# A change to a kernel

A Trainium2 kernel in raw Bass. Each change is traced through the code before it is run; then its result is given, and at the end why.

## The inputs

From the reference program:

~~~python
D_MODEL = 1024
BATCH = 1
SEQ = 512
DEPTH = 2
GRID_W = 64
CTX_LEN = 256
HEAD_DIM = 64
A_HEADS = D_MODEL // 128
A_KV_HEADS = A_HEADS // 4
A_GROUP = A_HEADS // A_KV_HEADS
B_HEADS = D_MODEL // 256
B_VDIM = 2 * HEAD_DIM
A_WIDTH = A_HEADS * HEAD_DIM
B_WIDTH = B_HEADS * B_VDIM
D_MIX = A_WIDTH + B_WIDTH
A_Q = A_HEADS * HEAD_DIM
A_KV = A_KV_HEADS * HEAD_DIM
B_QK = B_HEADS * 2 * HEAD_DIM
B_V = B_HEADS * B_VDIM
COL_SIZES = (A_Q, A_KV, A_KV, B_QK, B_QK, B_V)
D_IN = sum(COL_SIZES)
D_FF = ((8 * D_MODEL // 3 + 127) // 128) * 128
CONV_W = 3
Q_BLOCK = 128
ROPE_THETA = 10000.0
EPS = 1e-6
kernel_name = "hybrid_gqa_diffattn_convffn_dit"
_drawn_inputs = setup_inputs
def setup_inputs(seed: int = 0) -> dict:
    key = jax.random.key(seed)
    ks = jax.random.split(key, 24)
    f32 = jnp.float32
    nrm = lambda k, shape, s: jax.random.normal(k, shape, f32) * s
    return {
        "x": nrm(ks[0], (BATCH, SEQ, D_MODEL), 1.0),
        "c": nrm(ks[1], (BATCH, D_MODEL), 1.0),
        "ctx": nrm(ks[2], (BATCH, CTX_LEN, D_MODEL), 1.0),
        "c_ctx": nrm(ks[3], (D_MODEL,), 1.0),
        "w_ada": nrm(ks[4], (DEPTH, D_MODEL, 6 * D_MODEL), 0.3 * D_MODEL ** -0.5),
        "b_ada": nrm(ks[5], (DEPTH, 6 * D_MODEL), 0.02),
        "g_attn": 1.0 + nrm(ks[6], (DEPTH, D_MODEL), 0.02),
        "w_in": nrm(ks[7], (DEPTH, D_MODEL, D_IN), D_MODEL ** -0.5),
        "g_qa": 1.0 + nrm(ks[8], (DEPTH, HEAD_DIM), 0.02),
        "g_ka": 1.0 + nrm(ks[9], (DEPTH, HEAD_DIM), 0.02),
        "lam_q1": nrm(ks[10], (DEPTH, HEAD_DIM), 0.1),
        "lam_k1": nrm(ks[11], (DEPTH, HEAD_DIM), 0.1),
        "lam_q2": nrm(ks[12], (DEPTH, HEAD_DIM), 0.1),
        "lam_k2": nrm(ks[13], (DEPTH, HEAD_DIM), 0.1),
        "g_sub": 1.0 + nrm(ks[14], (DEPTH, B_VDIM), 0.02),
        "w_o": nrm(ks[15], (DEPTH, D_MIX, D_MODEL), D_MIX ** -0.5),
        "g_ffn": 1.0 + nrm(ks[16], (DEPTH, D_MODEL), 0.02),
        "w_up": nrm(ks[17], (DEPTH, D_MODEL, 2 * D_FF), D_MODEL ** -0.5),
        "conv_w": nrm(ks[18], (DEPTH, CONV_W, 2 * D_FF), CONV_W ** -0.5),
        "conv_b": nrm(ks[19], (DEPTH, 2 * D_FF), 0.02),
        "w_down": nrm(ks[20], (DEPTH, D_FF, D_MODEL), D_FF ** -0.5),
        "g_final": 1.0 + nrm(ks[21], (D_MODEL,), 0.02),
    }
def setup_inputs(seed=0):
    import zlib
    import numpy as np
    out = dict(_drawn_inputs(seed))
    spreads = {}
    factors = {'g_attn': 8.0,
     'g_qa': 8.0,
     'g_ka': 8.0,
     'lam_q1': 8.0,
     'lam_k1': 8.0,
     'lam_q2': 4.483,
     'lam_k2': 3.747,
     'g_sub': 8.0,
     'g_ffn': 8.0,
     'conv_b': 8.0,
     'g_final': 2.742}
    for name, (base, spread) in spreads.items():
        noise = np.random.default_rng([zlib.crc32(name.encode()), seed]).standard_normal(out[name].shape)
        drawn = base * np.exp(spread * noise) if base else spread * noise
        out[name] = __import__('jax').numpy.asarray(drawn.astype(out[name].dtype))
    for name, factor in factors.items():
        out[name] = (out[name] * factor).astype(out[name].dtype)
    return out
~~~

## The kernel

This version passes the check below. Parts that the changes do not touch are left out, as marked.

~~~python
import math
from contextlib import ExitStack
import concourse.bass as bass
from concourse import mybir
D = 1024
DEPTH = 2
SEQ, CTX = 512, 256
TOK = SEQ + CTX
GRID_W = 64
P = 128
HD = 64
KT = D // P
# ... lines 13 to 23 left out
LAYER_UNITS = IN_TILES + KT + 2 * FF_TILES + len(PARTS) * KT
N_UNITS = DEPTH * LAYER_UNITS
RAW, RING = 2, 4
# ... lines 27 to 40 left out
TAIL = 4
# ... lines 42 to 45 left out
FIRST_OUT = [4, 2]
# ... lines 47 to 63 left out
def unit0(l):
    return l * LAYER_UNITS
def in_unit(l, u):
    return unit0(l) + u
def wo_unit(l):
    return unit0(l) + IN_TILES
def half_unit(l, d, second):
    return wo_unit(l) + (RING + d // 2 if second else (d - FIRST_OUT[l]) // 2 % RING)
def part_tiles(l):
    return range(FIRST_OUT[l], KT)
def up_unit(l, part):
    return wo_unit(l) + KT + sum(2 * n + KT for n in PARTS[:part])
def down_unit(l, part):
    return up_unit(l, part) + 2 * PARTS[part]
# ... lines 78 to 97 left out
def mixing_plan(l, counts):
# ... lines 99 to 113 left out
    for n, it in enumerate(items):
# ... lines 115 to 123 left out
    units = [dict(u=u, c=in_unit(l, u), what=unit_kind(u), groups=unit_groups(l, u), banks=unit_banks(u))
             for u in range(IN_TILES)]
# ... lines 126 to 181 left out
        before = rope_free.get(u < 12)
# ... lines 183 to 197 left out
    def weights(c):
        u = c - RING - unit0(l)
# ... lines 200 to 208 left out
    for u in range(B_TILE):
        y = units[u]
        project(y)
        weights(unit0(l) + u + RING)
# ... lines 213 to 266 left out
    def b_unit(u):
        y = units[u]
        project(y)
        weights(unit0(l) + u + RING)
# ... lines 271 to 278 left out
    def home(y):
# ... lines 280 to 282 left out
        elif b == 1:
# ... lines 284 to 406 left out
    for it in items:
# ... lines 408 to 433 left out
    for d in part_tiles(l):
        u = half_unit(l, d, False) - wo_unit(l)
# ... lines 436 to 440 left out
        if d % 2:
            c = wo_unit(l) + RING + u
            wh = op("ACT", "WH", 1.06, 700 + d, [x["last"]], c=c, P=x["last"])
            wl = op("POOL", "WL", 2.45, 700 + d, [wh], c=c, WH=wh)
            if l == 0:
                op("SP", "LU", .1, 0, [wl], c=c + RAW)
# ... lines 447 to 454 left out
    for d in range(1, FIRST_OUT[l], 2):
        unit_job[half_unit(l, d, False) - wo_unit(l)] = n_part[0] + d + 1
# ... lines 457 to 497 left out
def backbone(nc, x_in, cc_in, small_in, lam_in, tab_in, sel_in, first_in, ada_in, w_in, out, x_spill, c_spill):
# ... lines 499 to 572 left out
    part_o = place("part_o", [P, KT - min(FIRST_OUT), TOK], f32, R_H)
# ... lines 574 to 578 left out
    w_raw = place("w_raw", [P, RAW, UNIT], f32, R_W)
# ... lines 580 to 622 left out
    with ctx:
# ... lines 624 to 644 left out
        w_lo_done = sem("w_lo_done")
# ... lines 646 to 735 left out
        def wait_unit(e, c, i=0):
# ... lines 737 to 739 left out
            elif r < IN_TILES + RING:
                e.wait_ge(part_done, parts_before(l) + plans[l]["unit_job"][r - IN_TILES])
            elif r < IN_TILES + KT:
                wait_tile(e, wo_unit(l) + 2 * (r - IN_TILES - RING) + 1)
# ... lines 744 to 747 left out
        def parts_before(l):
            return sum(p["parts"] + FIRST_OUT[p["l"]] for p in plans[:l])
# ... lines 750 to 776 left out
        def squares_base(j):
            return 0 if j == 0 else KT + (KT + TAIL) * (j - 1)
# ... lines 779 to 786 left out
        def tile_out(l, c, g):
            t0, t1 = token_groups(l)[g]
            if l == DEPTH - 1 and c - up_unit(l, 0) < RING - 1:
# ... lines 790 to 807 left out
        def _(sp):
            def load_unit(c, i=0, first=False):
                if not first:
                    sp.wait_ge(w_lo_done, 4 * i + (c - RAW + 1))
                sp.dma_start(w_raw[:, c % RAW, :], w_in[4 * i + c, :, :]).then_inc(w_loaded[c % RAW], 16)
# ... lines 813 to 819 left out
            def units(a, b):
                for c, n, turns in unit_runs(a, b):
                    if turns > 1:
                        with sp.Fori(0, turns) as i:
                            for j in range(n):
                                load_unit(c + j, i)
                    else:
                        for j in range(n):
                            load_unit(c + j)
# ... lines 829 to 832 left out
            for g in range(n_first):
                if g == n_first - 2:
                    for n in range(RAW):
# ... lines 836 to 840 left out
            for n in range(RAW, RING):
# ... lines 842 to 858 left out
            units(2 * RING, wo_unit(0) + RING + RAW)
# ... lines 860 to 874 left out
            next_unit = wo_unit(0) + RING + RAW + (KT - FIRST_OUT[0]) // 2
            n = MID_EARLY
            for ahead in (MID_EARLY + MID_LATE[0] + MID_SLOTS, MID_EARLY + sum(MID_LATE[:2]) + MID_SLOTS, MID_END - MID_ADA):
                while n < min(ahead, MID_END - MID_ADA):
                    load_mid(n)
                    n += 1
                load_unit(next_unit)
                next_unit += 1
            sp.wait_ge(pv_done, plans[0]["items"][-1]["V"][-1]["no"])
            sp.dma_start(c_bc[:, :, :], c_spill).then_inc(c_loaded, 16)
            for c in range(next_unit, up_unit(0, 0) + RING):
                load_unit(c)
            a = 5 * KT
            for part, n in enumerate(PARTS):
                u = up_unit(0, part) + RING
                with sp.Fori(0, n // 2) as i:
                    for j in (0, 2):
                        for unit in (u + j, u + j + 1):
                            load_unit(unit, i)
                        per_pair = ADA_PER_PAIR[part]
                        for tile in range(a + j // 2 * per_pair, a + (j // 2 + 1) * per_pair):
                            load_ada(tile, i, turn=2 * per_pair)
                a += n * ADA_PER_PAIR[part]
                u = down_unit(0, part) + RING
                for j in range(KT):
                    load_unit(u + j)
                    if j < ADA_IN_DOWN[part]:
                        load_ada(a)
                        a += 1
            assert a == DEPTH * N_ADA
            u = unit0(1) + RING
            units(u, u + RAW)
            load_sel(1)
            units(u + RAW, N_UNITS)
        @block.gpsimd
        def _(pool):
            def split_unit(c, i=0):
                pool.wait_ge(w_hi_done, 4 * i + (c + 1))
                nc.gpsimd.tensor_tensor(w_lo[:, c % RING, :], w_raw[:, c % RAW, :],
                                        w_hi[:, c % RING, :].bitcast(f32), ALU.subtract).then_inc(w_lo_done, 1)
            def units(a, b):
                for c, n, turns in unit_runs(a, b):
                    if turns > 1:
                        with pool.Fori(0, turns) as i:
                            for j in range(n):
                                split_unit(c + j, i)
                    else:
                        for j in range(n):
                            split_unit(c + j)
            def mixing(plan):
                for x in plan["order"]["POOL"]:
                    if x["kind"] == "WL":
                        split_unit(x["c"])
                    elif x["kind"] == "R1":
                        y = x["y"]
                        home = y["u"] >= 12
                        pool.wait_ge(proj_copied, y["EV"][0]["no"])
                        if x["before"]:
                            pool.wait_ge(roped_done, x["before"]["no"])
                        elif y["temps"]:
                            for done in scores_done:
                                pool.wait_ge(done, y["temps"]["no"])
                        nc.gpsimd.tensor_tensor(straight[home][:, :], raw_of(y)[:, 0:SEQ], tabs[:, 0, :], ALU.mult) \
                            .then_inc(straight_done, 1)
                    elif x["kind"] == "R2":
                        y = x["y"]
                        home = y["u"] >= 12
                        pool.wait_ge(swapped_done, y["SH"]["no"])
                        nc.gpsimd.tensor_tensor(swapped[home][:, :], swapped[home][:, :], tabs[:, 1, :], ALU.mult) \
                            .then_inc(swapped_scaled, 1)
                    else:
                        it = x["it"]
                        k = it["k1"] - it["k0"]
                        pool.wait_ge(recip_done, x["RC"]["no"])
                        buf = p_sb[:, it["slots"][x["lane"]], 0:k]
                        r = x["r"]
                        nc.gpsimd.tensor_tensor(buf, buf, ri[:, r:r + 1].broadcast_to([P, k]),
                                                ALU.mult).then_inc(scaled_done, 1)
            pool.wait_ge(w_lo_done, RAW)
            for n in range(RAW, RING):
# ... lines 955 to 964 stand in the diff
                for k, (bank, col) in enumerate(pieces):
                    r = n_r[:, cols + k:cols + k + 1].broadcast_to([P, P])
                    pe.wait_ge(scales_done, stat_index(s) + 1)
                    nc.tensor.matmul(ps[:, bank, col:col + P], r, ident, start=True, stop=True).then_inc(spread_done, 1)
            def first_norm_stats():
                pe.wait_ge(sqsum_done, KT)
                for t in range(n_tiles(norms[0])):
                    mm = nc.tensor.matmul(ps[:, 5, t:t + 1], sqsum[:, t * P:(t + 1) * P], ones[:, 0:1],
                                          start=True, stop=True)
                mm.then_inc(ss_done, 1)
            def first_norm_spread():
                spread_stats(("norm", 0, 0), 0, [(6 + t // 4, (t % 4) * P) for t in range(n_tiles(norms[0]))])
            def part_stats(j, i):
                _, t0, t1 = parts_of(j)[i]
                bank = stats_at(j, i)
                pe.wait_ge(sqsum_done, squares_base(j) + KT + i * TAIL)
                for n, t in enumerate(range(t0, t1, P)):
                    mm = nc.tensor.matmul(ps[:, bank, n:n + 1], sqsum[:, t:t + P], ones[:, 0:1],
                                          start=True, stop=True)
                mm.then_inc(ss_done, 1)
            def part_spread(j, i):
                _, t0, t1 = parts_of(j)[i]
                spread_stats(("norm", j, i), t0 // P, [(spread_at(j, i), n * P) for n in range((t1 - t0) // P)])
            def tail_units(c, kn, moving, j):
                l = (j - 1) // 2
                for i, (g, t0, t1) in enumerate(parts_of(j)):
                    for n in range(TAIL):
                        if i == 0:
                            pe.wait_ge(w_lo_done, (c + n if moving else half_unit(l, KT - TAIL + n, True)) + 1)
                            pe.wait_ge(bank_read, evac_index(c + n) - 3)
                        for k in range(kn):
                            if moving:
                                w = ((c + n) % RING, slice(k * P, (k + 1) * P))
                                lhs = (w_hi[:, w[0], w[1]], w_lo[:, w[0], w[1]])
                                rhs = (moving[0][:, k, t0:t1], moving[1][:, k, t0:t1])
                            else:
                                lhs, rhs = half_weights(l, KT - TAIL + n, k, True), half_output(k, True, t0, t1)
                            mm = three(ps[:, bank_of(c + n) + i, 0:t1 - t0], lhs, rhs, k == 0, k == kn - 1)
                        mm.then_inc(unit_done if i else tail_done, 1)
                        if i == 1 and n == 0:
                            part_stats(j, 0)
                        if i == 1 and n == 1:
                            part_spread(j, 0)
            def three(out, lhs, rhs, first, last):
                (lh, ll), (rh, rl_) = lhs, rhs
                nc.tensor.matmul(out, lh, rh, start=first, stop=False)
                nc.tensor.matmul(out, lh, rl_, start=False, stop=False)
                return nc.tensor.matmul(out, ll, rh, start=False, stop=last)
            def first_tiles(l):
                units = plans[l]["units"][:FIRST_TILES]
                for y in units:
                    pe.wait_ge(w_lo_done, y["c"] + 1)
                if l > 0:
                    for i, (g, t0, t1) in enumerate(parts_of(2 * l)):
                        if i == 1:
                            pe.wait_ge(bank_read, evac_index(units[0]["c"] - 1) + 1)
                        for k in range(KT):
                            pe.wait_ge(h_lo_done, h_no(2 * l, k, i) + 1)
                            for y in units:
                                w = (y["c"] % RING, slice(k * P, (k + 1) * P))
                                mm = three(ps[:, y["banks"][g], 0:t1 - t0], (w_hi[:, w[0], w[1]], w_lo[:, w[0], w[1]]),
                                           (h_hi[:, k, t0:t1], h_lo[:, k, t0:t1]), k == 0, k == KT - 1)
                                if k == KT - 1:
                                    mm.then_inc(proj_done, 1)
                            if i == 0 and k == STATS_AT:
                                part_stats(2 * l, 1)
                            if i == 0 and k == SPREAD_AT:
                                part_spread(2 * l, 1)
                    return
                for k in range(KT):
                    pe.wait_ge(h_lo_done, h_no(0, k, 1) + 1)
                    for y in units:
                        for g, (t0, t1) in enumerate(y["groups"]):
                            w = (y["c"] % RING, slice(k * P, (k + 1) * P))
                            mm = three(ps[:, y["banks"][g], 0:t1 - t0], (w_hi[:, w[0], w[1]], w_lo[:, w[0], w[1]]),
                                       (h_hi[:, k, t0:t1], h_lo[:, k, t0:t1]), k == 0, k == KT - 1)
                            if k == KT - 1:
                                mm.then_inc(proj_done, 1)
            def mixing(plan):
                l, units = plan["l"], plan["units"]
# ... lines 1045 to 1052 left out
                def project(x):
                    y, g = x["y"], x["g"]
                    t0, t1 = y["groups"][g]
                    if x["start"]:
                        pe.wait_ge(w_lo_done, y["c"] + 1)
# ... lines 1058 to 1158 left out
                def output_early(x):
# ... lines 1160 to 1162 left out
                    if x["first"]:
                        pe.wait_ge(w_lo_done, c + 1)
# ... lines 1165 to 1173 left out
                for x in plan["order"]["PE"]:
                    if x["kind"] == "WA":
                        output_early(x)
                    elif x["kind"] == "P":
                        project(x)
                    elif x["kind"] == "ST":
                        head_squares(x)
                    elif x["kind"] == "SP":
                        head_factors(x)
                    elif x["kind"] == "VT":
                        turn_values(x)
                    elif x["kind"] == "S":
                        scores(x)
                    elif x["kind"] == "T":
# ... lines 1188 to 1190 left out
            def sub_stats(l):
# ... lines 1192 to 1201 left out
                for b in range(B_HEADS):
# ... lines 1203 to 1205 left out
                    if FIRST_OUT[l] > 2:
                        output_part(l, 2, False, [b])
                if FIRST_OUT[l] > 2:
                    pe.wait_ge(o_normed, sub_sq[l] + B_HEADS)
                    output_part(l, 3, False)
            def output_part(l, d, second, ks=range(PART_A)):
                groups = token_groups(l)
                c = half_unit(l, d, second)
                pe.wait_ge(w_lo_done, c + 1)
                for k in ks:
# ... lines 1216 to 1219 left out
                    for g, (t0, t1) in enumerate(groups):
                        mm = three(ps[:, bank_of(wo_unit(l) + d) + g, 0:t1 - t0], half_weights(l, d, k, second),
                                   half_output(k, second, t0, t1), k == 0 and (not second or d >= FIRST_OUT[l]),
# ... lines 1223 to 1233 left out
            def feature_unit(c, i, groups, kn, moving, wait_bank):
                pe.wait_ge(w_lo_done, 4 * i + (c + 1))
# ... lines 1236 to 1244 left out
            def first_units(c, n, norm):
                for j in range(n):
                    pe.wait_ge(w_lo_done, c + j + 1)
                    pe.wait_ge(tail_read, TAIL * (norm - 1) + j + 1)
# ... lines 1249 to 1293 left out
            def down_start(c, groups, n, pair_end):
                for ks in (range(n - 2), range(n - 2, n)):
                    pe.wait_ge(a_lo_done, pair_end - n + ks[-1] + 1)
                    for j in range(2):
                        if ks[0] == 0:
                            pe.wait_ge(w_lo_done, c + j + 1)
# ... lines 1300 to 1309 left out
            for l in range(DEPTH):
# ... lines 1311 to 1317 left out
                first = wo_unit(l)
                for d in range(KT - TAIL):
                    output_part(l, d, True)
                tail_units(first + KT - TAIL, PART_A, None, 2 * l + 1)
                for part, n in enumerate(PARTS):
                    turns, c = n // 2, up_unit(l, part)
# ... lines 1324 to 1334 left out
                    for j in range(2, KT - TAIL if last else KT):
                        feature_unit(c + j, 0, groups, n, (a_hi, a_lo), True)
                    if last:
                        tail_units(c + KT - TAIL, n, (a_hi, a_lo), 2 * l + 2)
# ... lines 1339 to 1342 left out
        def _(act):
            A = nc.scalar.activation
            step = Steps(act, act_step)
            def unit_hi(c, i=0):
                if c >= RING:
                    wait_unit(act, c - RING, i)
                act.wait_ge(w_loaded[c % RAW], 32 * i + 16 * (c // RAW + 1))
                A(w_hi[:, c % RING, :], w_raw[:, c % RAW, :], ACT.Copy).then_inc(w_hi_done, 1)
# ... lines 1351 to 1383 left out
            def first_norm_hi():
# ... lines 1385 to 1387 left out
                for n in range(RAW):
# ... lines 1389 to 1395 left out
                for n in range(RAW, RING):
# ... lines 1397 to 1400 left out
            def tail_hi(c, j):
                final = j == len(norms) - 1
                def unit_and_square(n):
                    if c + n + RING < N_UNITS and j % 2 == 0:
                        unit_hi(c + n + RING)
                    if j % 2 and n % 2:
                        unit_hi(c + KT - TAIL + RAW + n // 2)
                    act.wait_ge(bank_read, evac_index(c + n) + 1)
                    square_part(j, 1, n)
                for n in range(TAIL):
                    act.wait_ge(tail_read, TAIL * (j - 1) + n + 1)
# ... lines 1412 to 1417 left out
                for n in range(2, TAIL):
                    if not final:
# ... lines 1420 to 1422 left out
                if not final:
                    for k in range(2 * (TAIL - 2), KT):
                        part_hi(j, 0, k)
                part_sd(j, 1)
                if not final:
# ... lines 1428 to 1435 left out
            def square_part(j, i, n):
                _, t0, t1 = parts_of(j)[i]
                d = KT - TAIL + n
                square_x(d, j, t0, t1, squares_base(j) + d + i * TAIL)
            def mixing(plan):
                l, units = plan["l"], plan["units"]
                groups = token_groups(l)
                def evacuate(x):
# ... lines 1444 to 1454 left out
                    elif y["u"] >= B_TILE:
# ... lines 1456 to 1500 left out
                def exponentials(x):
# ... lines 1502 to 1510 left out
                    else:
# ... lines 1512 to 1515 left out
                        elif it["n"] == 1:
# ... lines 1517 to 1522 left out
                def turned_hi(x):
# ... lines 1524 to 1528 left out
                    elif l == 0:
# ... lines 1530 to 1532 left out
                def output(x):
# ... lines 1534 to 1539 left out
                    else:
                        if it["j"] < 2:
                            act.wait_ge(roped_done, units[11]["AD"]["no"])
                        elif it["j"] == 2:
# ... lines 1544 to 1554 left out
                def part_out_copy(x):
# ... lines 1556 to 1561 left out
                    A(part_o[:, d - FIRST_OUT[l], t0:t1], ps[:, 7, 0:t1 - t0], ACT.Identity, bias=zero[:, :],
                      scale=mod[:, x["g"], gate:gate + 1]).then_inc(part_copied, 1)
                for x in plan["order"]["ACT"]:
# ... lines 1565 to 1567 left out
                    elif kind == "OH":
                        early_hi(x)
                    elif kind == "EA":
                        part_out_copy(x)
                    elif kind == "SD":
# ... lines 1573 to 1575 left out
                    elif kind == "EV":
                        evacuate(x)
                    elif kind == "SQ":
                        square(x)
                    elif kind == "HI":
                        high(x)
                    elif kind == "VH":
                        values_hi(x)
                    elif kind == "EX":
                        exponentials(x)
                    elif kind == "HT":
# ... lines 1587 to 1606 left out
            for l in range(DEPTH):
# ... lines 1608 to 1629 left out
                for c in range(wo_unit(l) + RING + (KT - FIRST_OUT[l]) // 2, wo_unit(l) + RING + KT // 2 - (FIRST_OUT[l] > 2)):
# ... lines 1631 to 1634 left out
                if FIRST_OUT[l] > 2:
                    unit_hi(wo_unit(l) + 2 * RING - 1)
                for d in range(KT - TAIL):
                    act.wait_ge(bank_read, evac_index(wo_unit(l) + d) + 1)
                    square_x(d, 2 * l + 1, 0, T, squares_base(2 * l + 1) + d)
                    if d % 2:
                        unit_hi(up_unit(l, 0) + d // 2)
                tail_hi(wo_unit(l) + KT - TAIL, 2 * l + 1)
                for part, n in enumerate(PARTS):
                    pair0 = l * FF_TILES + sum(PARTS[:part])
                    A(act_scrap[:, :], sm[:, 0:1], ACT.Silu)
                    def pairs(i, s=0, part=part, pair0=pair0, groups=groups, T=T, l=l):
                        for half in range(2 * s, 2 * s + 2):
                            for gv, buf in enumerate((conv_g, conv_v)):
                                c = up_unit(l, part) + 2 * half + gv
# ... lines 1650 to 1658 left out
                            act.wait_ge(bank_read, 4 * i + (evac_index(up_unit(l, part) + 2 * half) + 1))
# ... lines 1660 to 1669 left out
                    for d in range(KT - TAIL if last_part else KT):
                        c = down_unit(l, part) + d
                        if c + RING < N_UNITS:
# ... lines 1673 to 1676 left out
                tail_hi(down_unit(l, len(PARTS) - 1) + KT - TAIL, 2 * l + 2)
# ... lines 1678 to 1685 left out
        def _(dve):
# ... lines 1687 to 1722 left out
            def split_unit(c):
                dve.wait_ge(w_hi_done, c + 1)
                V.tensor_tensor(w_lo[:, c % RING, :], w_raw[:, c % RAW, :], w_hi[:, c % RING, :].bitcast(f32),
                                ALU.subtract).then_inc(w_lo_done, 1)
# ... lines 1727 to 1747 left out
            def first_units_lo():
                for c in range(RAW):
                    dve.wait_ge(w_hi_done, c + 1)
                    V.tensor_tensor(w_lo[:, c, :], w_raw[:, c, :], w_hi[:, c, :].bitcast(f32), ALU.subtract) \
                        .then_inc(w_lo_done, 1)
            def norm_gains(gs, scale_at, gain, streams=2):
                for s in range(streams):
                    step(V.scalar_tensor_tensor(gs[:, s, :], mod[:, s, scale_at:scale_at + KT], 1.0,
                                                sm[:, gain:gain + KT], ALU.add, ALU.mult))
            def stats_scales(s, at, cols):
                dve.wait_ge(sd_done, stat_index(s) + 1)
                V.reciprocal(n_r[:, at:at + cols], n_sd[:, at:at + cols]).then_inc(scales_done, 1)
            def add_squares(d, t0, t1, n):
                dve.wait_ge(sq_done, n + 1)
                if d > 0:
                    dve.wait_ge(sqsum_done, n)
                    V.tensor_tensor(sqsum[:, t0:t1], sqsum[:, t0:t1], sqt[:, n % 2, t0:t1], ALU.add).then_inc(sqsum_done, 1)
                else:
                    V.tensor_copy(sqsum[:, t0:t1], sqt[:, n % 2, t0:t1]).then_inc(sqsum_done, 1)
            def add_part(j, i, n):
                _, t0, t1 = parts_of(j)[i]
                d = KT - TAIL + n
                add_squares(d, t0, t1, squares_base(j) + d + i * TAIL)
            def part_scales(j, i):
                _, t0, t1 = parts_of(j)[i]
                stats_scales(("norm", j, i), t0 // P, (t1 - t0) // P)
            def part_spread_wait(j, i):
                s = ("norm", j, i)
                dve.wait_ge(spread_done, stat_base(s) + stat_tiles(s))
            def part_scaled(j, i, k):
                g, t0, t1 = parts_of(j)[i]
                if j == len(norms) - 1:
                    scale, dst, done = sm[:, S_GFIN + k:S_GFIN + k + 1], y_sb[:, k, t0:t1], y_done
                else:
                    gs = gs1 if j % 2 == 0 else gs2
                    scale, dst, done = gs[:, g, k:k + 1], ht[:, k % 2, t0:t1], ht_done
                    if k >= 2:
                        dve.wait_ge(h_lo_done, h_no(j, k - 2, i) + 1)
                V.scalar_tensor_tensor(dst, x_sb[:, k, t0:t1], scale, ps[:, spread_at(j, i), 0:t1 - t0],
                                       ALU.mult, ALU.mult).then_inc(done, 1)
            def part_lo(j, i, k):
                g, t0, t1 = parts_of(j)[i]
                l = j // 2
                sh = 0 if j % 2 == 0 else 3 * KT
                dve.wait_ge(h_hi_done, h_no(j, k, i) + 1)
                V.scalar_tensor_tensor(h_lo[:, k, t0:t1], ht[:, k % 2, t0:t1], mod[:, g, l * N_ADA + sh + k:l * N_ADA + sh + k + 1],
                                       h_hi[:, k, t0:t1].bitcast(f32), ALU.add, ALU.subtract).then_inc(h_lo_done, 1)
            def first_norm():
                s = ("norm", 0, 0)
                first_pieces_lo(0)
                stats_scales(s, 0, n_tiles(norms[0]))
                first_pieces_lo(1)
                first_units_lo()
                first_pieces_lo(2)
                first_pieces_lo(3)
                first_modulation()
                dve.wait_ge(spread_done, stat_base(s) + stat_tiles(s))
                for k in range(KT):
                    for i in range(2):
                        part_scaled(0, i, k)
                    if k >= 1:
                        for i in range(2):
                            part_lo(0, i, k - 1)
                for i in range(2):
                    part_lo(0, i, KT - 1)
            def tail(c, gate, j):
                l = (j - 1) // 2
                final = j == len(norms) - 1
                def update_part(i, n):
                    g, t0, t1 = parts_of(j)[i]
                    d = KT - TAIL + n
                    if i == 0:
                        dve.wait_ge(tail_done, TAIL * (j - 1) + n + 1)
                    else:
                        wait_tile(dve, c + n)
                    xs = x_sb[:, d, t0:t1]
                    V.scalar_tensor_tensor(xs, ps[:, bank_of(c + n) + i, 0:t1 - t0],
                                           mod[:, g, l * N_ADA + gate + d:l * N_ADA + gate + d + 1],
                                           xs, ALU.mult, ALU.add).then_inc(bank_read if i else tail_read, 1)
                update_part(0, 0)
                for n in range(1, TAIL):
                    update_part(0, n)
                    add_part(j, 0, n - 1)
                add_part(j, 0, TAIL - 1)
                update_part(1, 0)
# ... lines 1833 to 1839 stand in the diff
                        part_scaled(j, 0, k)
                        if k in (2, 5):
                            update_part(1, 2 + k // 3)
                        if k in (3, 6):
# ... lines 1844 to 1849 stand in the diff
                        if k in (1, 3):
                            update_part(1, 2 + k // 2)
                        if k in (2, 4):
# ... lines 1853 to 1858 stand in the diff
                    part_scaled(j, 1, k)
                    if not final:
# ... lines 1861 to 1866 stand in the diff
                    y = x["y"]
                    dve.wait_ge(proj_copied, y["EV"][0]["no"])
                    if x["before"]:
                        dve.wait_ge(roped_done, x["before"]["no"])
                    elif y["temps"]:
                        for done in scores_done:
                            dve.wait_ge(done, y["temps"]["no"])
                    V.stream_shuffle(swapped[y["u"] >= 12][:, :], raw_of(y)[:, 0:SEQ],
                                     list(range(16, 32)) + list(range(16))).then_inc(swapped_done, 1)
                def roped(x):
                    y = x["y"]
                    home = y["u"] >= 12
                    dve.wait_ge(straight_done, y["R1"]["no"])
                    dve.wait_ge(swapped_scaled, y["R2"]["no"])
                    V.tensor_tensor(raw_of(y)[:, 0:SEQ], straight[home][:, :], swapped[home][:, :], ALU.add) \
                        .then_inc(roped_done, 1)
                def normed(x):
                    y = x["y"]
                    dve.wait_ge(head_spread, y["SP"]["no"])
                    dve.wait_ge(roped_done, y["AD"]["no"])
                    dve.wait_ge(proj_copied, y["EV"][-1]["no"])
                    for g, (t0, t1) in enumerate(y["groups"]):
                        ins = V.tensor_tensor(raw_of(y)[:, t0:t1], raw_of(y)[:, t0:t1],
                                              ps[:, y["SP"]["banks"][g], 0:t1 - t0], ALU.mult)
                    ins.then_inc(head_normed, 1)
                def low(x):
                    y = x["y"]
                    n = y["width"]
                    hi, lo = halves_of(y)
                    dve.wait_ge(qk_hi_done, y["HI"]["no"])
                    V.tensor_tensor(lo[:, 0:n], raw_of(y)[:, 0:n], hi[:, 0:n].bitcast(f32), ALU.subtract) \
                        .then_inc(qk_lo_done, 1)
                def values_lo(x):
                    y = x["y"]
                    k0, k1 = x["k0"], x["k1"]
                    dve.wait_ge(v_hi_done, x["VH"]["no"])
                    src = ps[:, x["bank"], 0:(k1 - k0) * P]
                    if y["u"] < B_TILE:
                        hi, lo = va[:, k0:k1, :, 0, :], va[:, k0:k1, :, 1, :]
                        src = src.rearrange("p (k m d) -> p k m d", m=2, d=HD)
                    else:
                        b = (y["u"] - B_TILE) // 3
                        hi, lo = vb_hi[b][:, k0:k1, :], vb_lo[b][:, k0:k1, :]
                        src = src.rearrange("p (k d) -> p k d", d=P)
                    V.tensor_tensor(lo, src, hi.bitcast(f32), ALU.subtract).then_inc(v_lo_done, 1)
                def maximum(x):
                    m, sid, it = x["m"], x["sid"], x["it"]
                    k = it["k1"] - it["k0"]
                    dve.wait_ge(scores_done[m], x["S"]["no"])
                    src = ps[:, 2 * m:2 * m + 2, :].rearrange("p a b -> p (a b)")[:, 0:k]
                    V.tensor_reduce(nb[:, sid % 8:sid % 8 + 1], src, AX.X, ALU.max, negate=True).then_inc(bias_done, 1)
                def reciprocal(x):
                    sid = x["sid"]
                    dve.wait_ge(exp_done, x["EX"]["no"])
                    if x["before"]:
                        dve.wait_ge(scaled_done, x["before"]["no"])
                    V.reciprocal(ri[:, sid % 8:sid % 8 + 1], rs[:, sid % 8:sid % 8 + 1]).then_inc(recip_done, 1)
                def combine(x):
                    it, sid = x["it"], x["sid"]
                    k = it["k1"] - it["k0"]
                    c = slice(sid % 8, sid % 8 + 1)
                    dve.wait_ge(recip_done, x["RC"]["no"])
                    dve.wait_ge(exp_done, x["S"]["EX"][0]["no"])
                    step(V.tensor_scalar(rl[:, c], ri[:, c], nlam[:, l:l + 1], sum_col(it, x["S"]["qt"]), ALU.mult, ALU.mult))
                    buf = p_sb[:, it["slots"][x["lane"]], 0:k]
                    V.scalar_tensor_tensor(buf, ptmp[x["tmp"]][:, 0:k], rl[:, c], buf, ALU.mult, ALU.add) \
                        .then_inc(probs_done, 1)
                def turned_lo(x):
                    tid, n = x["tid"], x["it"]["cols"]
                    hi, lo = pt_hi[tid % TURNS], pt_lo[tid % TURNS]
                    dve.wait_ge(pt_hi_done, x["HT"]["no"])
                    V.tensor_tensor(lo[:, 0:n], ps[:, 4 + tid % TURNS, 0:n], hi[:, 0:n].bitcast(f32), ALU.subtract) \
                        .then_inc(pt_lo_done, 1)
                def output_add(x):
                    it, n = x["it"], x["it"]["cols"]
                    dve.wait_ge(o_copied, it["OC"]["no"])
                    r = slice(HD * (it["j"] % 2), HD * (it["j"] % 2) + HD)
                    dst = o_sb[r, it["j"] // 2:it["j"] // 2 + 3:2, it["t0"]:it["t1"]]
                    V.tensor_tensor(dst, ps[HD:P, 6, 0:n].rearrange("p (m t) -> p m t", m=2), dst, ALU.add) \
                        .then_inc(o_added, 1)
# ... lines 1947 to 1953 left out
                for x in plan["order"]["DVE"]:
# ... lines 1955 to 1959 left out
                    elif kind == "gate":
                        add_bias(2 * KT, 3 * KT)
                        V.memset(act_scrap[:, :], 0.0).then_inc(gate_ready, 1)
                    elif kind == "OL":
                        early_lo(x)
                    elif kind == "AS":
                        ada_stream(x["c"], x["s"])
                    elif kind == "SR":
                        dve.wait_ge(head_sd_done, plan["SD"]["no"])
                        V.reciprocal(head_r[:, :], head_r[:, :]).then_inc(head_r_done, 1)
                    elif kind == "SH":
                        swap(x)
                    elif kind == "AD":
                        roped(x)
                    elif kind == "FM":
                        normed(x)
                    elif kind == "LO":
                        low(x)
                    elif kind == "VL":
                        values_lo(x)
                    elif kind == "MX":
                        maximum(x)
                    elif kind == "RC":
                        reciprocal(x)
                    elif kind == "CB":
                        combine(x)
                    elif kind == "LOT":
# ... lines 1987 to 2013 left out
            for l in range(DEPTH):
# ... lines 2015 to 2050 left out
                if l == 0:
                    split_unit(wo_unit(l) + 2 * RING - 2)
# ... lines 2053 to 2055 left out
                for d in part_tiles(l):
                    V.tensor_tensor(x_sb[:, d, 0:T], x_sb[:, d, 0:T], part_o[:, d - FIRST_OUT[l], 0:T], ALU.add) \
                        .then_inc(part_added, 1)
                if l == 0:
                    split_unit(wo_unit(l) + 2 * RING - 1)
                    ada_late(2)
                for d in range(KT - TAIL):
                    if d >= FIRST_OUT[l]:
                        dve.wait_ge(part_added, sum(KT - n for n in FIRST_OUT[:l]) + d - FIRST_OUT[l] + 1)
                    update(wo_unit(l) + d, 2 * KT, d)
# ... lines 2066 to 2073 left out
                dve.wait_ge(part_added, sum(KT - n for n in FIRST_OUT[:l + 1]))
                add_squares(KT - TAIL - 1, 0, T, squares_base(2 * l + 1) + KT - TAIL - 1)
                tail(wo_unit(l) + KT - TAIL, 2 * KT, 2 * l + 1)
                for part, n in enumerate(PARTS):
# ... lines 2078 to 2080 left out
                    def pairs(i, s=0, part=part, pair0=pair0, l=l, groups=groups, T=T, ada0=ada0,
                              per_pair=per_pair):
                        for half in range(2 * s, 2 * s + 2):
                            for gv, buf in enumerate((conv_g, conv_v)):
                                c = up_unit(l, part) + 2 * half + gv
# ... lines 2086 to 2133 left out
                    for d in range(KT - TAIL if last else KT):
# ... lines 2135 to 2146 left out
                tail(down_unit(l, len(PARTS) - 1) + KT - TAIL, 5 * KT, 2 * l + 2)
_OUT_SHAPE = (P, KT, SEQ)
def kernel(x, c, ctx, c_ctx, w_ada, b_ada, g_attn, w_in, g_qa, g_ka, lam_q1, lam_k1, lam_q2, lam_k2,
# ... lines 2150 to 2201 left out
    stream = np.zeros((N_UNITS, P, UNIT), f)
    aq, ak, av, bq, bk, bv = 0, 512, 640, 768, 1280, 1792
    for l in range(DEPTH):
# ... lines 2205 to 2209 left out
        stream[unit0(l):unit0(l) + IN_TILES] = tiles(w_in[l][:, np.concatenate(cols)])
# ... lines 2211 to 2216 left out
        for part, n in enumerate(PARTS):
            k0 = sum(PARTS[:part])
            u = up_unit(l, part)
# ... lines 2220 to 2233 left out
~~~

## The check

Each version is built for the chip and then run in the instruction-level simulator with its race detector on. The run must end, and the outputs must be finite and agree with the reference within bounds. A version can fail by a data race, a semaphore race, a deadlock, NaN or inf, wrong values, a read of memory that it has not written, or a refusal by the build. The simulator fills memory that was never written with NaN and refuses most reads of bytes that still belong to an earlier tile. The race detector takes semaphore waits and drains, with what follows from them, as order. Queue order serves between TensorE's matmuls and transposes, except in the row-tile case below; on another engine it does not order a compute instruction's write after an earlier compute instruction's read, whatever the distance. It also counts as data races, when nothing orders them, two engines on one PSUM bank and 32-partition quadrant, reads included; two matmuls from different row tiles of one tiling mode into one bank and quadrant; and two Pool instructions in which different Q7 cores both read or both write the same 16 partitions, the cores being counted from each operand's start partition. A wait on an engine's compute instruction covers its earlier compute instructions. Most reads of SBUF or PSUM bytes last written under another tensor's name are refused, padding included.

## Change 1, to the kernel above

~~~diff
--- before.py
+++ after.py
@@ -955,10 +955,15 @@
                 split_unit(n)
             pool.wait_ge(tab_loaded, 16)
             for l in range(DEPTH):
+                if l:
+                    pool.wait_ge(w_lo_done, unit0(l) + RING)
                 mixing(plans[l])
                 if l == 0:
                     pool.wait_ge(w_lo_done, up_unit(0, 0))
-                units(wo_unit(l) + RING + (KT - FIRST_OUT[l]) // 2 if l else up_unit(0, 0), min(unit0(l + 1) + RING, N_UNITS))
+                u = up_unit(l, 0)
+                units(wo_unit(l) + RING + (KT - FIRST_OUT[l]) // 2 if l else u, u + RAW)
+                pool.wait_ge(w_lo_done, u + RING)
+                units(u + RING, min(unit0(l + 1) + 1, N_UNITS))
         @block.tensor
         def _(pe):
             def spread_stats(s, cols, pieces):
@@ -1833,7 +1838,17 @@
                 part_scales(j, 0)
                 update_part(1, 1)
                 add_part(j, 1, 0)
-                add_part(j, 1, 1)
+                if final:
+                    ahead = []
+                elif j % 2:
+                    ahead = [c + KT - TAIL + RAW, c + KT - TAIL + RAW + 1]
+                else:
+                    ahead = [c + RING + n for n in range(1, RING)]
+                if ahead:
+                    dve.wait_ge(w_lo_done, ahead[0])
+                    split_unit(ahead[0])
+                else:
+                    add_part(j, 1, 1)
                 part_spread_wait(j, 0)
                 if final:
                     for k in range(KT):
@@ -1844,6 +1859,7 @@
                             add_part(j, 1, 1 + k // 3)
                 else:
                     part_scaled(j, 0, 0)
+                    add_part(j, 1, 1)
                     for k in range(1, KT):
                         part_scaled(j, 0, k)
                         part_lo(j, 0, k - 1)
@@ -1853,6 +1869,8 @@
                             add_part(j, 1, 1 + k // 2)
                     part_lo(j, 0, KT - 1)
                 part_scales(j, 1)
+                if ahead:
+                    split_unit(ahead[1])
                 part_spread_wait(j, 1)
                 part_scaled(j, 1, 0)
                 for k in range(1, KT):
@@ -1861,6 +1879,8 @@
                         part_lo(j, 1, k - 1)
                 if not final:
                     part_lo(j, 1, KT - 1)
+                if ahead[2:]:
+                    split_unit(ahead[2])
             def mixing(plan):
                 l, units = plan["l"], plan["units"]
                 def swap(x):
~~~

### Trace

1. Hunks in order.
- Pool: a new wait on `w_lo_done` before `mixing(plans[1])`. The long `units(...)` call is cut in two around `wait_ge(w_lo_done, u + RING)`, and its upper end becomes `unit0(l + 1) + 1`.
- DVE `tail`: `ahead` is built. `split_unit(ahead[0])` takes the place of `add_part(j, 1, 1)` when the tail is not final. It touches `w_lo`, `w_raw`, `w_hi`, `w_lo_done`, `w_hi_done`.
- DVE: `add_part(j, 1, 1)` moves behind `part_scaled(j, 0, 0)`. It touches `sqt`, `sqsum`, `sqsum_done`, `sq_done`.
- DVE: `split_unit(ahead[1])` goes behind `part_scales(j, 1)`.
- DVE: `split_unit(ahead[2])` goes at the end of the tail.

2. Is every unit split exactly once? `up_unit(l, 0)` is wo+8. Odd j is called with c = wo+4, so `c + KT - TAIL + RAW` = wo+10 = up+2, and the next is up+3. Pool does up, up+1, then resumes at up+4. Even j=2 has c = down+4, so `c + RING + n` = down+8+n, which is unit0(1)+1, +2, +3. Pool stops after unit0(1)+0. For l=1 the end is min(N_UNITS+1, N_UNITS) = N_UNITS, and final j=4 has `ahead = []`. In l=1 Pool still starts at wo+7. No gap and no overlap.

3. `w_lo_done` now has increments from Pool and DVE. Can a wait be met by the wrong ones? Pool's last increment before the handover gives up+2 (or unit0(1)+1). DVE executes `dve.wait_ge(w_lo_done, ahead[0])`, the same number, before its first increment. Pool resumes only at u+4 or unit0(1)+4. DVE's own splits follow one another, so every count has one producer order. SP's `c - RAW + 1` keeps its meaning. This closes.

4. Memory of the DVE split. `dve.wait_ge(w_hi_done, c + 1)` follows ACT's `unit_hi`, which waited `w_loaded` and, through `wait_unit`, the PE's last use of unit c-4. For up+2 that is wo+6, released by `wait_tile` of wo+5; for up+3 it is wo+7, released by tile wo+7. The older `w_lo` write of the slot is covered by the `ahead[0]` wait. SP reloads the raw slot only after the new increment. The operands are the SBUF tensors of the existing `split_unit`. No race.

5. Does DVE stall on ACT at `split_unit(up+2)`? ACT's `unit_hi(up+2)` stands in `unit_and_square(1)`, ahead of `square_part(j, 1, 1)`. The old `add_part(j, 1, 1)` at this place waited for that square, so the hi wait is weaker than the former wait. It needs tile wo+5, PE's i=1, n=1, whose matmuls precede `part_spread(j, 0)`. The raw load of up+2 needs `w_lo_done` at up+1. ACT made hi for up and up+1 at d=1 and d=3, before the tail, so Pool reaches up+2 unaided. This closes.

6. The moved add. Square indices for part 1 are base+8 to base+11, with `sqt` slot n % 2. Square base+11 must reuse the slot of base+9, which is the moved add. DVE needs only base+9's square for it. The unseen calls are around ACT lines 1412 to 1422; the visible loop runs n=2, 3, so n=0, 1 are read as coming before it. ACT then does hi for k=0, 1. DVE goes `part_scaled(0)`, add (1,1), `part_scaled(1)`, `part_lo(0)`, `update_part(1, 2)`; k=2 adds (1,2); k=3 updates n=3; k=4 adds (1,3). Add order stays 8, 9, 10, 11, so `dve.wait_ge(sqsum_done, n)` is met in order. The final tail keeps its add in the `else`. No cycle.

7. Even tail, j=2. Pool's split of unit0(1)+0 needs ACT's n=0 hi, and ACT's n=1 hi makes +1. SP may load +2 after count unit0(1)+1, and +3 after unit0(1)+2, which is DVE's early split. ACT's hi of +3 at n=3 therefore waits for an instruction DVE has already passed. `split_unit(+2)` and `split_unit(+3)` come after ACT's n=2 and n=3 work. Pool cannot start WL for +4 until `unit0(l) + RING`. This closes on the ACT and SP side.

8. Can PE wait for a late split that itself waits for PE? `part_scales(j, 1)` needs `sd_done`, whose statistics come from PE's `part_stats(j, 1)`. For j=2 that stands in `first_tiles(1)`, behind `pe.wait_ge(w_lo_done, y["c"] + 1)` for every unit in `[:FIRST_TILES]`. With two tiles the highest count is unit0(1)+2, made by the early split. With three it would be unit0(1)+3, made only after `part_scales(2, 1)`: a cycle. The value of `FIRST_TILES` is left out. The arrangement (Pool +0, DVE +1 early, +2 later) fits two, but does not prove it.

9. The same for odd j. `first_units` waits `w_lo_done, c + j + 1` for j below n; the call and its statistics are left out. `c - up_unit(l, 0) < RING - 1` points to three units at most in the last layer, needing up+2, which is split early. Count up+4 is needed only with four. A fourth unit would be the cycle again, but the visible hint speaks against it.

10. Later PE consumers. `feature_unit` for up+3 comes after `first_units`, when `split_unit(ahead[1])` no longer depends on further PE work than the part-1 statistics. For the mixing units, +3 is split after `part_lo(2, 1, 7)`, which relies on PE's part-1 spread inside the i=0 pass. If two first tiles are right, the split is free to run before PE needs it.

11. Weighing. Counts, slots and engine handovers close on the printed lines. The riskiest access is DVE's write of `w_lo` for `ahead[0]`, closed by `dve.wait_ge(w_hi_done, c + 1)` together with the `ahead[0]` wait. The one open danger is a deadlock if `FIRST_TILES` is three or more. The forecast is a pass, with that deadlock as the runner-up.

Verdict before the run: it passes the check (chance of passing: 64 in 100).

### Result

The version passed the check. It also gave the right result on a Trainium2 chip.

## Why change 1 passed

A near version failed with a semaphore race:

~~~text
SemaphoreRace: DVE (I-14316) increments semaphore 127:w_lo_done from 28 to 29 and is not ordered after SP (I-303)'s wait for it >= 28, which can be met by Pool (I-844) (incremented it to 28) and also by this update: on hardware the wait may pass after either.
~~~

From that version to this one:

~~~diff
--- before.py
+++ after.py
@@ -1846,4 +1846,5 @@
                     ahead = [c + RING + n for n in range(1, RING)]
                 if ahead:
+                    dve.wait_ge(w_lo_done, ahead[0])
                     split_unit(ahead[0])
                 else:
~~~

The fragile place is the handover of `w_lo_done` from Pool to DVE. Both engines increment it, as they already did before the change, and SP waits on it before overwriting a raw slot.

`D_IN` is 2304, or 18 tiles of 128 columns. `IN_TILES` is not printed, but 18 gives `wo_unit(0)` = 18 and `up_unit(0, 0)` = 26. Then `ahead[0]` in the first tail is unit 28. The message fits: DVE goes from 28 to 29, and Pool made 28. SP's wait for 28 is likely `load_unit(29)`, since `c - RAW + 1` = 28.

In the near version DVE waits only `w_hi_done` for unit 28. That follows the load of unit 28, which needed count 27, so nothing put Pool's split of unit 27 before DVE's increment. The message states the rule: one wait must not be meetable by two unordered updates.

`dve.wait_ge(w_lo_done, ahead[0])` holds DVE until Pool has made 28, so DVE can only make 29. In the other direction, `pool.wait_ge(w_lo_done, u + RING)` holds Pool until DVE's two splits are counted. `unit0(l) + RING` does this before `mixing(plans[1])`.

The trace in hindsight. The forecast was right. Step 3 decided it: it matched the `ahead[0]` wait to Pool's last count and found both returns to Pool guarded. The near run confirms the first of these: without that wait the handover to DVE races. Both versions have the guards on the returns, so it does not test them.

Step 8's question about `FIRST_TILES` and step 9's about the first units rested on constants and calls left out. The pass settles both for the simulator: no deadlock cycle closed. The right result on the chip shows that its run ended too. Step 6 assumed the order of ACT calls left out, and step 10 assumed that up+3 is used after `first_units`. No cycle appeared there either. Step 11 called the `w_lo` write the riskiest access; the near run points to the increment that goes with it.

To carry over. When a second engine takes over increments of a shared counting semaphore, check that its first increment is ordered after the previous engine's last one, as by a wait for that count, and that the previous engine's next increment is likewise ordered after the new one's last; a data wait such as `w_hi_done` may not imply that order.
